# PSUM pools reopened per phase (eight single banks or the double-bank layout), attention steps regrouped two at a time with extra transpose space, and the up-projection start-up rearranged

A Trainium2 kernel in Tile, reviewed for correctness before it was run.

## The reference

~~~python
import math
import jax, jax.numpy as jnp
from jax import lax
import numpy as np
D_MODEL = 1024
BATCH = 1
SEQ = 2048
DEPTH = 1
LRU_WIDTH = D_MODEL
LRU_BLOCKS = 16
LRU_BLOCK_W = LRU_WIDTH // LRU_BLOCKS
CONV_WIDTH = 4
LRU_C = 8.0
HEAD_DIM = 64
N_Q_HEADS = 16
N_KV_HEADS = 2
GQA_GROUP = N_Q_HEADS // N_KV_HEADS
ATTN_WIDTH = N_Q_HEADS * HEAD_DIM
KV_WIDTH = N_KV_HEADS * HEAD_DIM
WINDOW = 128
BLOCK = 128
IN_WIDTH = 2 * LRU_WIDTH + ATTN_WIDTH + 2 * KV_WIDTH
MIX_WIDTH = LRU_WIDTH + ATTN_WIDTH
D_FF = 4 * D_MODEL
EPS = 1e-6
NEG_INF = -1e30
kernel_name = "hymba_rglru_swa_sink_hybrid"
def rmsnorm(x, g):
    x32 = x.astype(jnp.float32)
    y = x32 * lax.rsqrt(jnp.mean(x32 * x32, axis=-1, keepdims=True) + EPS)
    return (y * g.astype(jnp.float32)).astype(x.dtype)
def causal_depthwise_conv(x, w, b):
    t = x.shape[1]
    xp = jnp.pad(x, ((0, 0), (CONV_WIDTH - 1, 0), (0, 0)))
    y = sum(w[k] * xp[:, k:k + t] for k in range(CONV_WIDTH))
    return y + b
def rg_lru(x, w_a, b_a, w_x, b_x, lam):
    bsz, t, _ = x.shape
    xb = x.reshape(bsz, t, LRU_BLOCKS, LRU_BLOCK_W)
    gate_r = jax.nn.sigmoid(jnp.einsum('btnc,ncd->btnd', xb, w_a).reshape(bsz, t, LRU_WIDTH) + b_a)
    gate_i = jax.nn.sigmoid(jnp.einsum('btnc,ncd->btnd', xb, w_x).reshape(bsz, t, LRU_WIDTH) + b_x)
    r32 = gate_r.astype(jnp.float32)
    log_a = -LRU_C * r32 * jax.nn.softplus(-lam.astype(jnp.float32))
    a = jnp.exp(log_a)
    mult = jnp.sqrt(-jnp.expm1(2.0 * log_a))
    bterm = mult * (gate_i * x).astype(jnp.float32)
    def combine(lhs, rhs):
        a_l, b_l = lhs
        a_r, b_r = rhs
        return a_l * a_r, a_r * b_l + b_r
    _, h = lax.associative_scan(combine, (a, bterm), axis=1)
    return h.astype(x.dtype)
def sliding_window_sink_attention(q, k, v, sinks):
    bsz, t, _ = q.shape
    nb = t // BLOCK
    qb = q.reshape(bsz, nb, BLOCK, N_KV_HEADS, GQA_GROUP, HEAD_DIM)
    kb = k.reshape(bsz, nb, BLOCK, N_KV_HEADS, HEAD_DIM)
    vb = v.reshape(bsz, nb, BLOCK, N_KV_HEADS, HEAD_DIM)
    zero_blk = jnp.zeros_like(kb[:, :1])
    kp = jnp.concatenate([zero_blk, kb], axis=1)
    vp = jnp.concatenate([zero_blk, vb], axis=1)
    kwin = jnp.concatenate([kp[:, :-1], kp[:, 1:]], axis=2)
    vwin = jnp.concatenate([vp[:, :-1], vp[:, 1:]], axis=2)
    scale = 1.0 / math.sqrt(HEAD_DIM)
    scores = jnp.einsum('bnqhgd,bnkhd->bnhgqk', qb, kwin).astype(jnp.float32) * scale
    blk = jnp.arange(nb)[:, None, None]
    qpos = blk * BLOCK + jnp.arange(BLOCK)[None, :, None]
    kpos = (blk - 1) * BLOCK + jnp.arange(2 * BLOCK)[None, None, :]
    mask = (kpos <= qpos) & (kpos > qpos - WINDOW) & (kpos >= 0)
    scores = jnp.where(mask[None, :, None, None], scores, NEG_INF)
    sink = sinks.astype(jnp.float32).reshape(1, 1, N_KV_HEADS, GQA_GROUP, 1, 1)
    m = jnp.maximum(jnp.max(scores, axis=-1, keepdims=True), sink)
    p = jnp.exp(scores - m)
    denom = jnp.sum(p, axis=-1, keepdims=True) + jnp.exp(sink - m)
    probs = (p / denom).astype(v.dtype)
    out = jnp.einsum('bnhgqk,bnkhd->bnqhgd', probs, vwin)
    return out.reshape(bsz, t, ATTN_WIDTH)
def setup_inputs(seed: int = 0) -> dict:
    key = jax.random.key(seed)
    ks = jax.random.split(key, 24)
    f32 = jnp.float32
    def nrm(k, shape, scale):
        return jax.random.normal(k, shape, f32) * scale
    def gain(k, n):
        return jnp.ones((DEPTH, n), f32) + 0.02 * jax.random.normal(k, (DEPTH, n), f32)
    x = jax.random.normal(ks[0], (BATCH, SEQ, D_MODEL), f32)
    base = jax.random.uniform(ks[9], (DEPTH, LRU_WIDTH), f32, minval=0.9, maxval=0.999)
    s = base ** (1.0 / LRU_C)
    lru_lambda = jnp.log(s) - jnp.log1p(-s)
    return {
        "x": x,
        "norm_mix_g": gain(ks[1], D_MODEL),
        "w_in": nrm(ks[2], (DEPTH, D_MODEL, IN_WIDTH), D_MODEL ** -0.5),
        "conv_w": nrm(ks[3], (DEPTH, CONV_WIDTH, LRU_WIDTH), CONV_WIDTH ** -0.5),
        "conv_b": nrm(ks[4], (DEPTH, LRU_WIDTH), 0.02),
        "w_gate_a": nrm(ks[5], (DEPTH, LRU_BLOCKS, LRU_BLOCK_W, LRU_BLOCK_W), LRU_BLOCK_W ** -0.5),
        "b_gate_a": nrm(ks[6], (DEPTH, LRU_WIDTH), 0.02),
        "w_gate_x": nrm(ks[7], (DEPTH, LRU_BLOCKS, LRU_BLOCK_W, LRU_BLOCK_W), LRU_BLOCK_W ** -0.5),
        "b_gate_x": nrm(ks[8], (DEPTH, LRU_WIDTH), 0.02),
        "lru_lambda": lru_lambda,
        "attn_sinks": nrm(ks[10], (DEPTH, N_Q_HEADS), 0.5),
        "lru_out_g": gain(ks[11], LRU_WIDTH),
        "attn_out_g": gain(ks[12], ATTN_WIDTH),
        "w_out": nrm(ks[13], (DEPTH, MIX_WIDTH, D_MODEL), MIX_WIDTH ** -0.5),
        "norm_mlp_g": gain(ks[14], D_MODEL),
        "w_mlp_up": nrm(ks[15], (DEPTH, D_MODEL, D_FF), D_MODEL ** -0.5),
        "w_mlp_down": nrm(ks[16], (DEPTH, D_FF, D_MODEL), D_FF ** -0.5),
        "norm_final_g": jnp.ones((D_MODEL,), f32) + 0.02 * jax.random.normal(ks[17], (D_MODEL,), f32),
    }
def reference(x, norm_mix_g, w_in, conv_w, conv_b, w_gate_a, b_gate_a, w_gate_x, b_gate_x,
              lru_lambda, attn_sinks, lru_out_g, attn_out_g, w_out, norm_mlp_g,
              w_mlp_up, w_mlp_down, norm_final_g):
    s1 = LRU_WIDTH
    s2 = 2 * LRU_WIDTH
    s3 = s2 + ATTN_WIDTH
    s4 = s3 + KV_WIDTH
    for l in range(DEPTH):
        hn = rmsnorm(x, norm_mix_g[l])
        proj = jnp.einsum('btd,de->bte', hn, w_in[l])
        x_lru = proj[..., :s1]
        g_lru = proj[..., s1:s2]
        q = proj[..., s2:s3]
        k = proj[..., s3:s4]
        v = proj[..., s4:]
        xc = causal_depthwise_conv(x_lru, conv_w[l], conv_b[l])
        h = rg_lru(xc, w_gate_a[l], b_gate_a[l], w_gate_x[l], b_gate_x[l], lru_lambda[l])
        y_lru = h * jax.nn.gelu(g_lru, approximate=True)
        y_attn = sliding_window_sink_attention(q, k, v, attn_sinks[l])
        mixed = jnp.concatenate([rmsnorm(y_lru, lru_out_g[l]),
                                 rmsnorm(y_attn, attn_out_g[l])], axis=-1)
        x = x + jnp.einsum('bte,ed->btd', mixed, w_out[l])
        hm = rmsnorm(x, norm_mlp_g[l])
        up = jnp.einsum('btd,df->btf', hm, w_mlp_up[l])
        x = x + jnp.einsum('btf,fd->btd', jnp.square(jax.nn.relu(up)), w_mlp_down[l])
    return rmsnorm(x, norm_final_g)
_drawn_inputs = setup_inputs
def setup_inputs(seed=0):
    import zlib
    import numpy as np
    out = dict(_drawn_inputs(seed))
    spreads = {}
    factors = {'b_gate_a': 8.0,
     'b_gate_x': 8.0,
     'attn_sinks': 8.0,
     'lru_out_g': 5.394,
     'attn_out_g': 5.409,
     'norm_mlp_g': 3.805,
     'norm_final_g': 2.88}
    for name, (base, spread) in spreads.items():
        noise = np.random.default_rng([zlib.crc32(name.encode()), seed]).standard_normal(out[name].shape)
        drawn = base * np.exp(spread * noise) if base else spread * noise
        out[name] = __import__('jax').numpy.asarray(drawn.astype(out[name].dtype))
    for name, factor in factors.items():
        out[name] = (out[name] * factor).astype(out[name].dtype)
    return out
~~~

## The kernel before

This version passed the check below.

Parts that the change does not touch are left out, as marked.

~~~python
from contextlib import ExitStack
import concourse.bass as bass
import concourse.tile as tile
from concourse import mybir
from concourse.masks import make_identity
from concourse._compat import with_exitstack
F32 = mybir.dt.float32
F32R = mybir.dt.float32r
F16 = mybir.dt.float16
U32 = mybir.dt.uint32
BF16 = mybir.dt.bfloat16
AF = mybir.ActivationFunctionType
ALU = mybir.AluOpType
AX = mybir.AxisListType
PSUM = bass.MemoryType.PSUM
P = 128
SEQ = 2048
D = 1024
KT = D // P
T = 1024
NCH = SEQ // T
NT = T // P
HALF = 512
NF = 4 * D // P
HD = 64
WIN = 128
EPS = 1e-6
NEG = -1e30
PSCALE = 32768.0
V_CW, V_CB, V_BA, V_BX, V_LAM, V_LG, V_AG = 0, 4, 5, 6, 7, 8, 9
@with_exitstack
def hybrid_block_kernel(
    ctx: ExitStack,
    tc: tile.TileContext,
    x: bass.AP,
    w_in: bass.AP,
    w_out: bass.AP,
    w_up: bass.AP,
    w_down: bass.AP,
    w_gate: bass.AP,
# ... lines 41 to 46 left out
):
# ... lines 48 to 52 left out
    def chained(ins):
        if chain[0] is not None:
            tc.add_manual_dep(
# ... lines 56 to 59 left out
    def after(ins, other):
        tc.add_manual_dep(
            ins.ins, other.ins.name,
            mybir.DependencyInfo(mybir.DependencyClass.NoSync, mybir.DependencyReason.DATA),
            reason="order of work")
    def f32(ap):
        return ap.bitcast(F32)
    const = ctx.enter_context(tc.tile_pool(name="const", bufs=1))
    small = ctx.enter_context(tc.tile_pool(name="small", bufs=4))
    slots = ctx.enter_context(tc.tile_pool(name="slots", bufs=1))
    ps_stack = ExitStack()
    mmp = ps_stack.enter_context(tc.tile_pool(name="mmp", bufs=1, space=PSUM))
    hbp = ps_stack.enter_context(tc.tile_pool(name="hbp", bufs=1, space=PSUM))
    def S(tag, name, dt=F32, shape=(P, D)):
        return slots.tile(list(shape), dt, name=name, tag=tag)
    def U(i, name, dt=F32, shape=(P, D)):
        return S(f"u{i}", name, dt, shape)
    def H(n, part, kp, name, dt=F32R, shape=(P, 2, HALF)):
        return S(f"h{n * 8 + part * 4 + kp}", name, dt, shape)
    def H_TAG(n, part, kp):
        return f"h{n * 8 + part * 4 + kp}"
    turn = {"r": 0, "w": 0}
    def R(name, dt=F32, shape=(P, D)):
        turn["r"] = (turn["r"] + 1) % 4
        return S(f"r{turn['r']}", name, dt, shape)
    def W(name, dt=F32R, shape=(P, D)):
        turn["w"] = (turn["w"] + 1) % 5
        return S(f"w{turn['w']}", name, dt, shape)
    def bank(i, name, shape=(P, HALF)):
        if i < 2:
            return hbp.tile(list(shape), F32, name=name, tag="b01", bufs=2)
        return hbp.tile(list(shape), F32, name=name, tag=f"b{i}")
    def pair(i, name):
        return [bank(2 * i, name), bank(2 * i + 1, name)]
    mm_next = [0]
    def mm(name, i=None):
        if i is None:
            i = mm_next[0]
            mm_next[0] ^= 1
        return mmp.tile([P, D], F32, name=name, tag=f"mm{i}")
    def mm_halves(name, i=None):
        ps = mm(name, i)
        return [ps[:, :HALF], ps[:, HALF:]]
    X1_SLOT = (0, 1, 2, 7, 6, 3, 5, 4)
    ident = const.tile([P, P], F32, name="ident")
    make_identity(nc, ident)
    vec = const.tile([P, 10, KT], F32, name="vec")
    snk = const.tile([P, 16], F32, name="snk")
    epst = const.tile([P, 1], F32, name="epst")
    nc.gpsimd.memset(epst, EPS)
    warm = const.tile([P, 1], F32, name="warm")
    act.activation(warm, epst, AF.Sqrt)
    negt = const.tile([P, 1, P], F32, name="negt")
# ... lines 113 to 115 left out
    prevm = const.tile([P, 1, P], U32, name="prevm")
    dve.tensor_copy(prevm, negt)
    dve.memset(negt, NEG)
    kcar = const.tile([P, 2, 2, 2 * P], F32R, name="kcar")
    vcar = const.tile([P, P], F32, name="vcar")
    halo = const.tile([P, KT, 3], F32, name="halo")
    hcar = const.tile([P, KT], F32, name="hcar")
# ... lines 123 to 125 left out
    gd = const.tile([P, 2, 2, P], F32R, name="gd")
    dve.memset(f32(gd), 0.0)
    def kv_load(i):
        raw = R("wraw")
        nc.sync.dma_start(raw, w_in[KT * 3 + i])
        return raw
    def split_weight(src, at=None, eng=None, raw=None):
        if raw is None:
            raw = R("wraw")
            nc.sync.dma_start(raw, src)
        if at is None:
            hi, lo = W("whi"), W("wlo")
        else:
            hi, lo = U(at[0], "whi", F32R), U(at[1], "wlo", F32R)
        act.activation(hi, raw, AF.Copy)
        (eng or dve).tensor_tensor(lo, raw, f32(hi), op=ALU.subtract)
        return hi, lo
    def rstd_of(ss, n, nm):
        r = small.tile([P, n], F32, name="rs_" + nm, tag="rs_" + nm)
# ... lines 145 to 147 left out
    def sumsq(src, nm, ss=None):
        if ss is None:
            ss = small.tile([P, 1], F32, name="ss_" + nm, tag="ss_" + nm)
        junk = small.tile([P, D], BF16, name="junk", tag="junk", bufs=1)
# ... lines 152 to 156 left out
    def hk(parts, k):
        return parts[k // 2][:, k % 2, :]
    def norm_a(src, xn, g, nm):
        r = rstd_of(sumsq(src, nm), 1, nm)
        dve.scalar_tensor_tensor(out=xn, in0=src, scalar=r, in1=g, op0=ALU.mult, op1=ALU.mult)
# ... lines 162 to 171 left out
    def split_ps(o, hi, lo):
        act.activation(hi, o, AF.Copy)
        dve.tensor_tensor(lo, o, f32(hi), op=ALU.subtract)
    def norm_b(xns, ht, tp, banks):
        n, tt = divmod(2 * tp, NT // 2)
        ts = slice(tt * P, (tt + 2) * P)
# ... lines 178 to 191 left out
    def stage1(c):
        ht = new_h()
        xs = {}
        def load(t, g):
            xt = U(8 + t, "xt") if c == 0 else R("xt")
            r0 = c * T + t * P
            nc.sync.dma_start(xt, x[r0:r0 + P, :])
            if g is None:
                g = load_g(g_mix)
            xs[t] = xt
            return g
        def first_steps():
# ... lines 204 to 206 left out
            wr = [kv_load(i) for i in range(2)]
            for t in range(4, NT):
                load(t, g)
            for tp in range(NT // 2):
                for t in (2 * tp, 2 * tp + 1):
                    norm_a(xs[t], xs[t], g, "mix")
                ps = (pair(0, "tps") if tp == 1 else mm_halves("tps", 0)) + (
                    pair(1, "tps") if tp else mm_halves("tps", 1))
                norm_b([xs.pop(2 * tp), xs.pop(2 * tp + 1)], ht, tp, ps)
                yield wr
        def steps():
            g = None
            for t in range(2):
                g = load(t, g)
                norm_a(xs[t], xs[t], g, "mix")
            for tp in range(NT // 2):
                for t in (2 * tp + 2, 2 * tp + 3):
                    if t < NT:
                        load(t, g)
                        norm_a(xs[t], xs[t], g, "mix")
                ps = mm_halves("tps", 0) + pair(0, "tps")
                norm_b([xs.pop(2 * tp), xs.pop(2 * tp + 1)], ht, tp, ps)
                yield
        return ht, steps() if c else first_steps()
# ... lines 231 to 234 left out
    C_TAGS = ("u0", "u1", "u12")
    class Up:
        def __init__(self, c):
            self.c = c
            self.xns = {}
            self.next = (None, None)
            two = (P, 2, HALF)
            def quarter(tags):
                return [[S(tags[2 * part + q], "hm", F32R, two) for q in range(2)] for part in range(2)]
            self.quarter = quarter
            self.braw = [U(12 + kp, "braw", F32, two) for kp in range(4)]
            self.h = {"B11": quarter([H_TAG(0, p_, q) for p_ in range(2) for q in range(2)]),
                      "B21": quarter([H_TAG(1, p_, q) for p_ in range(2) for q in range(2)])}
            self.ws = {}
            self.cn = 0
        def token_tile(self, t, src, g):
            xn = S(("r1", "r3")[t % 2], "xn")
            norm_a(src, xn, g, "mlp")
            self.xns[t] = xn
            if t % 2 == 0:
                return
            banks = mm_halves("tps", 0) + mm_halves("tps", 1)
            xns = [self.xns.pop(t - 1), self.xns.pop(t)]
            os = flip2(xns, banks)
            t0 = (t - 1) % (NT // 2) * P
            ts = slice(t0, t0 + 2 * P)
            if t < NT // 2:
                for kp, o in enumerate(os):
                    act.activation(self.braw[kp][:, :, ts], o, AF.Copy)
                    hq = self.h[("B11", "B21")[kp // 2]]
                    split_ps(o, hq[0][kp % 2][:, :, ts], hq[1][kp % 2][:, :, ts])
                return
            if t == NT // 2 + 1:
                two = (P, 2, HALF)
                self.x3 = [U(q, "x3", F32, two) for q in range(2)]
                self.y2 = [U((2, 7)[q], "y2", F32, two) for q in range(2)]
                self.h["T2"] = self.quarter([H_TAG(0, p_, 2 + q) for p_ in range(2) for q in range(2)])
                self.h["B22"] = self.quarter([H_TAG(1, p_, 2 + q) for p_ in range(2) for q in range(2)])
            for q in range(2):
                o12, o22 = os[q], os[2 + q]
                t1, x3, y2 = self.braw[q][:, :, ts], self.x3[q][:, :, ts], self.y2[q][:, :, ts]
                dve.tensor_tensor(t1, o12, t1, op=ALU.subtract)
                act.activation(x3, o12, AF.Copy)
                dve.tensor_tensor(y2, o22, t1, op=ALU.subtract)
                hq = self.h["T2"]
                act.activation(hq[0][q][:, :, ts], y2, AF.Copy)
                dve.tensor_tensor(x3, o22, x3, op=ALU.subtract)
                dve.tensor_tensor(hq[1][q][:, :, ts], y2, f32(hq[0][q][:, :, ts]), op=ALU.subtract)
            hq = self.h["B22"]
            for q in range(2):
                split_ps(os[2 + q], hq[0][q][:, :, ts], hq[1][q][:, :, ts])
        def sums(self):
            def split(name, tags, raws):
                hq = self.h[name] = self.quarter(tags)
                for q in range(2):
                    act.activation(hq[0][q], raws[q], AF.Copy)
                    dve.tensor_tensor(hq[1][q], raws[q], f32(hq[0][q]), op=ALU.subtract)
            t4 = self.braw[2:]
            for q in range(2):
                dve.tensor_tensor(t4[q], t4[q], self.y2[q], op=ALU.subtract)
            split("T4", ("u16", "u17", "u18", "u19"), t4)
            split("T3", ("u6", "u3", "u5", "u4"), self.x3)
            split("T1", ("u8", "u9", "u2", "u7"), self.braw[:2])
        def weights(self, fp):
            r1, r2 = S(f"r{fp % 2}", "wraw"), S(f"r{2 + fp % 2}", "wraw")
            nc.sync.dma_start(r1, w_up[2 * fp])
            nc.sync.dma_start(r2, w_up[2 * fp + 1])
            lo, hi = slice(0, HALF), slice(HALF, D)
            a1h, a1l = W("a1h"), W("a1l")
            act.activation(a1h, r1, AF.Copy)
            dve.tensor_tensor(a1l, r1, f32(a1h), op=ALU.subtract)
            self.ws[fp] = {"A11": (a1h[:, lo], a1l[:, lo]), "A12": (a1h[:, hi], a1l[:, hi])}
            if fp != 1:
                self.weight_sums(fp, r1, r2)
            else:
                self.raws = r1, r2
        def weight_sums(self, fp, r1, r2):
            lo, hi = slice(0, HALF), slice(HALF, D)
            s12 = U(10, "s12", F32, (P, 2, HALF))
            pool.tensor_tensor(s12[:, 0], r2[:, lo], r2[:, hi], op=ALU.add)
            pool.tensor_tensor(s12[:, 1], s12[:, 0], r1[:, lo], op=ALU.subtract)
            pool.tensor_tensor(r2[:, lo], r1[:, lo], r2[:, lo], op=ALU.subtract)
            pool.tensor_tensor(r1[:, hi], r1[:, hi], s12[:, 1], op=ALU.subtract)
            s12h, s12l = W("s12h", F32R, (P, 2, HALF)), W("s12l", F32R, (P, 2, HALF))
            act.activation(s12h, s12, AF.Copy)
            dve.tensor_tensor(s12l, s12, f32(s12h), op=ALU.subtract)
            f2h, f2l = W("f2h"), U(20, "f2l", F32R)
            act.activation(f2h, r2, AF.Copy)
            dve.tensor_tensor(f2l, r2, f32(f2h), op=ALU.subtract)
            s4 = U(21, "s4", F32R, (P, 2, HALF))
            act.activation(s4[:, 0], r1[:, hi], AF.Copy)
            dve.tensor_tensor(s4[:, 1], r1[:, hi], f32(s4[:, 0]), op=ALU.subtract)
            self.ws[fp] |= {"S2": (s12h[:, 1], s12l[:, 1]), "S1": (s12h[:, 0], s12l[:, 0]),
                            "S3": (f2h[:, lo], f2l[:, lo]), "A22": (f2h[:, hi], f2l[:, hi]),
                            "S4": (s4[:, 0], s4[:, 1])}
        def prod(self, ps, fp, an, bn, first):
            w, h = self.ws[fp][an], self.h[bn]
            for k in range(KT // 2):
                ks = slice(k * P, (k + 1) * P)
                for i, (a_, b_) in enumerate(((0, 0), (0, 1), (1, 0))):
                    pe.matmul(ps, w[a_][:, ks], hk(h[b_], k), start=first and k == 0 and i == 0,
                              stop=k == KT // 2 - 1 and i == 2, skip_group_check=True)
        def hidden(self):
            self.cn += 1
            return S(C_TAGS[self.cn % 3], "hid")
        def pair(self, fp):
            pa, pb = bank(fp % 2 * 2, "pa"), bank(fp % 2 * 2 + 1, "pb")
            qr = mm("qr", fp % 2)
            pq, pr = qr[:, :HALF], qr[:, HALF:]
            lo, hi = slice(0, HALF), slice(HALF, D)
            sc = U((11, 15)[fp % 2], "sc", F32, (P, 2, HALF))
            self.prod(pa, fp, "A11", "B11", True)
            act.activation(sc[:, 0], pa, AF.Copy)
            yield
            self.prod(pb, fp, "A12", "B21", True)
            c1 = self.hidden()
            dve.tensor_tensor(c1[:, lo], pb, sc[:, 0], op=ALU.add)
            yield
            self.prod(pa, fp, "S2", "T2", False)
            act.activation(sc[:, 1], pa, AF.Copy)
            yield
            self.prod(pq, fp, "A22", "T4", True)
            yield
            self.prod(pa, fp, "S3", "T3", False)
            s3 = small.tile([P, HALF], F32, name="s3", tag="s3", bufs=1)
            act.activation(s3, pa, AF.Copy)
            c2 = self.hidden()
            dve.tensor_tensor(c2[:, lo], pq, s3, op=ALU.add)
            yield
            self.prod(pr, fp, "S1", "T1", True)
            dve.tensor_tensor(c2[:, hi], pr, s3, op=ALU.add)
            act.activation(c2, c2, AF.Relu)
            act.activation(c2, c2, AF.Square)
            yield
            self.prod(pr, fp, "S4", "B22", False)
            dve.tensor_tensor(c1[:, hi], pr, sc[:, 1], op=ALU.add)
            act.activation(c1, c1, AF.Relu)
            act.activation(c1, c1, AF.Square)
# ... lines 373 to 379 left out
            for o, y in enumerate((c1[:, lo], c2[:, hi], a12[:, 1], c2[:, lo], c1[:, hi], a4, a12[:, 0])):
                nc.sync.dma_start(actd[self.c][g][:, :, o, r * 2 * P:(r + 1) * 2 * P],
                                  y.rearrange("p (s n) -> p s n", s=2))
            yield
        def run(self, ahead=None):
            c = self.c
            first = [self.pair(0), self.pair(1)]
            for i in range(2):
                if i == 1:
                    self.weights(1)
                for _ in range(2):
                    next(first[i])
                if i == 0:
                    self.sums()
            for i in range(2):
                for n, _ in enumerate(first[i]):
                    if i == 0 and n == 1:
                        self.weight_sums(1, *self.raws)
                    if i == 1 and n == 0:
                        self.weights(2)
            steps = None
            for fp in range(2, NF // 2):
                for n, _ in enumerate(self.pair(fp)):
                    if n == 1 and fp + 1 < NF // 2:
                        self.weights(fp + 1)
                    if fp + 1 == NF // 2 and c + 1 < NCH:
                        if n == 2:
                            hn, steps = stage1(c + 1)
                        if n >= 3:
                            next(steps)
                        if n == 4:
                            self.wkv = [split_weight(w_in[KT * 3 + i], at=(16 + 2 * i, 17 + 2 * i))
                                        for i in range(2)]
                    if ahead:
                        ahead(fp, n)
            self.next = (hn, steps) if steps else (None, None)
    def new_kv():
        k = mm("kps", 1)
        return k, ((k[:, :HALF], k[:, HALF:]), pair(0, "vps"))
    hn, steps = stage1(0)
    for t, wr in enumerate(steps):
        if t == 1:
            wkv = [split_weight(None, raw=r) for r in wr]
            nc.sync.dma_start(vec, vecs)
            nc.sync.dma_start(snk, sinks)
            kps, kv_ps = new_kv()
            for i in range(2):
                proj_mm(kv_ps[i], wkv[i], hn, (0,))
    for c in range(NCH):
        ydr = [tc.dram_tile([P, T], F32, name=f"ydr{c}_{j}") for j in range(KT)]
        if c > 0:
            wkv = up.wkv
            kps, kv_ps = new_kv()
            for i in range(2):
# ... lines 434 to 456 left out
        vm = small.tile([P, 4], F32, name="vm")
# ... lines 458 to 462 left out
        usc = small.tile([P, 2], F32, name="usc")
# ... lines 464 to 482 left out
        def new_q(j):
            w = split_weight(w_in[16 + j])
            ps = mm("qps", j % 2)
            def piece(i):
                n, k = divmod(i, 4)
                proj_mm((ps[:, :HALF], ps[:, HALF:]), w, hn, (n,), (2 * k, 2 * k + 1))
            def done():
# ... lines 490 to 496 left out
                return qs
            return piece, done
        class Head:
            def __init__(self, h, q, yq):
                self.h, self.q, self.yq = h, q, yq
                self.kv = h // 8
                hh = h % 2
                self.st = U(11 + 2 * hh, "st", F32, (P, NT, P))
                self.mx = small.tile([P, NT], F32, name="mx")
                self.ls = small.tile([P, NT], F32, name="ls")
                self.pf = {}
            def scores(self, p):
                sc = bank(0, "sc", (P, 2, 2 * P))
                for i in range(2):
                    b = 2 * p + i
                    for pt in range(2):
                        pe.matmul(sc[:, i, :], self.q[:, b * P:(b + 1) * P],
                                  keys(self.kv, pt, b), start=(pt == 0), stop=(pt == 1))
                cur, prv = sc[:, :, P:], sc[:, :, :P]
                if c == 0 and p == 0:
                    dve.copy_predicated(out=cur[:, 0:1], mask=prevm, data=negt)
                    dve.copy_predicated(out=cur[:, 1:2], mask=prevm, data=prv[:, 1:2])
# ... lines 519 to 523 left out
                for i in range(2):
                    b = 2 * p + i
                    ins = act.activation(self.st[:, b, :], cur[:, i, :], AF.Exp, bias=self.mx[:, b:b + 1],
                                         accum_out=self.ls[:, b:b + 1])
                    if self.h == NH - 1:
                        chained(ins)
            def sums(self):
                es = small.tile([P, NT], F32, name="es")
                act.activation(es, self.mx, AF.Exp, bias=snk[:, self.h:self.h + 1])
                dve.tensor_tensor(self.ls, self.ls, es, op=ALU.add)
                dve.tensor_scalar(self.ls, self.ls, PSCALE, None, op0=ALU.mult)
                dve.reciprocal(self.ls, self.ls)
            def probs(self, p):
                tp = tpb[:, p % 2]
                for i in range(2):
                    pe.transpose(tp[:, i, :], self.st[:, 2 * p + i, :], ident)
                pf = U((20, 21, 12, 14)[pf_next[0] % 4], "pf", F16, (P, 3, 2, 2, P))
                pf_next[0] += 1
                act.activation(pf[:, 0, 0], tp, AF.Copy, scale=PSCALE)
                dve.scalar_tensor_tensor(out=pf[:, 0, 1], in0=tp, scalar=PSCALE, in1=pf[:, 0, 0],
                                         op0=ALU.mult, op1=ALU.subtract)
                nc.gpsimd.affine_select(out=pf[:, 1], in_=pf[:, 0], compare_op=ALU.is_gt, fill=0.0, base=0,
                                        pattern=[[0, 4], [-1, P]], channel_multiplier=1)
# ... lines 547 to 549 left out
            def values(self, p):
                pf = self.pf.pop(p)
                if p == 0:
                    self.av = bank(3, "av", (P, NT, HD))
                for i in range(2):
                    b = 2 * p + i
# ... lines 556 to 563 left out
                if p == 3:
                    rb = self.ls.unsqueeze(2).to_broadcast([P, NT, HD])
                    hh = self.h % 2
                    ins = dve.tensor_tensor(self.yq[:, :, hh * HD:(hh + 1) * HD], self.av, rb, op=ALU.mult)
                    if self.h == 3:
                        muls.append(ins)
        acca = U(19, "acca")
        tpb = bank(2, "tp", (P, 2, 2, P))
        def flip(j, yq):
            yt = U(15, "yt")
            tp = mm("ytp", j % 2)
            for b in range(NT):
                pe.transpose(tp[:, b * P:(b + 1) * P], yq[:, b, :], ident)
            act.activation(yt, tp, AF.Copy, scale=usc[:, j // 4:j // 4 + 1])
            nc.gpsimd.dma_start(ydr[j], yt)
            if j == 0:
# ... lines 580 to 586 left out
        def token_rstd(acc, nm):
            ss8 = small.tile([P, NT], F32, name="ss8" + nm)
# ... lines 589 to 594 left out
        def lru_a(j, xps):
            def vcol(i):
                return vec[:, i, j:j + 1]
            wgr = small.tile([P, 2, HD], F32, name="wgr", tag="wgr", bufs=2)
# ... lines 599 to 617 left out
        def new_x(j):
            w = split_weight(w_in[j])
            ps = mm("xps", (j + 1) % 2 if j else 0)
            def piece(i):
                proj_mm((ps[:, :HALF], ps[:, HALF:]), w, hn, (0, 1), (i,))
            return piece, lambda: lru_a(j, ps)
        def new_gate(j):
            w = split_weight(w_in[8 + j])
            if j == 0:
                ps = mm("gpps", 1)
                ps = [ps[:, :HALF], ps[:, HALF:]]
            else:
                ps = pair(0, "gpps")
            def piece(i):
                if j < KT - 1:
                    proj_mm(ps, w, hn, (0, 1), (i,))
# ... lines 634 to 636 left out
            def done():
                ge = U(10 if j == 0 else 15 if j % 2 and j < KT - 1 else 19, "ge")
                for m in range(2):
                    chained(act.activation(ge[:, m * HALF:(m + 1) * HALF], ps[m], AF.Gelu_apprx_tanh))
                return ge
            return piece, done
        def whole(new):
            piece, done = new
            for i in range(8):
                piece(i)
            return done()
        NH = 2 * KT
        qs, yqs, heads, muls = {}, {}, {}, []
        pf_next = [0]
        late = []
        piece, done = new_q(0)
        for i in range(8):
            piece(i)
        qs[0] = done()
        piece, done = new_q(1)
        for i in range(4):
            piece(i)
        lru_in = None
        for s in range(NH + 1):
            j = s // 2
            if s < NH:
                if s % 2 == 0:
                    yqs[j] = U(3 + j % 2, "yq", F32, (P, NT, P))
                heads[s] = Head(s, qs[j][s % 2], yqs[j])
            if s % 2 == 1:
                if j + 2 < KT:
                    piece, done = new_q(j + 2)
                else:
                    piece, done = (new_x if j + 2 == KT else new_gate)(0)
            for p in range(4):
                if s < NH:
                    heads[s].scores(p)
                    if p == 3:
                        heads[s].sums()
                if len(late) == 4:
                    for _ in range(2):
                        heads[late[0][0]].values(late.pop(0)[1])
                if s > 0:
                    heads[s - 1].probs(p)
                    late.append((s - 1, p))
                    if p == 3 and s % 2 == 1 and s > 1:
                        flip(j - 1, yqs[j - 1])
                piece(p if s % 2 else 4 + p)
            if s % 2 == 0:
                if j + 1 < KT:
                    qs[j + 1] = done()
                elif j + 1 == KT:
                    lru_in = done()
                else:
                    lru_in.append(done())
        for h, p in late:
            heads[h].values(p)
        flip(KT - 1, yqs[KT - 1])
        r_at = token_rstd(acca, "at")
# ... lines 696 to 699 left out
        if c == 0:
            cpos = const.tile([P, KT], F32, name="cpos")
            cneg = const.tile([P, KT], F32, name="cneg")
            c2 = const.tile([P, KT], F32, name="c2")
            lam = vec[:, V_LAM, :]
            def ctile(nm):
                return small.tile([P, KT], F32, name=nm, tag="c_" + nm, bufs=1)
# ... lines 707 to 777 left out
        for j in range(KT):
            if j == KT - 1:
                ys = new_h()
                wo = []
                for i in range(3):
                    split_at(ys, i)
                    wo.append(split_wo(i))
            lru_b(j, parts)
            if j + 1 < KT:
                parts = whole(new_x(j + 1))
                parts.append(whole(new_gate(j + 1)))
        r_lr = token_rstd(accq, "lr")
        x1 = []
        for t in range(NT):
            xt = U(X1_SLOT[t], "x1")
            r0 = c * T + t * P
            nc.gpsimd.dma_start(xt, x[r0:r0 + P, :])
            x1.append(xt)
        hm = None
        for grp in range(2):
            if grp == 1:
                ys = new_h()
# ... lines 800 to 802 left out
            for k0, kn in (((0, 3), (3, 3), (6, 2)), ((0, 4), (4, 4)))[grp]:
                wk = wo or [split_wo(grp * KT + k0 + k) for k in range(kn)]
                wo = None
                last = grp == 1 and k0 == 4
                if last:
                    g2 = load_g(g_mlp)
                    up = Up(c)
                for t in range(NT):
                    n, tt = divmod(t, NT // 2)
                    if last:
                        ps = pair(t % 2, "ops")
                    else:
                        ps = mm_halves("ops") if t % 3 else pair(0, "ops")
                    for k in range(kn):
                        yh = hk(ys[n][0], k0 + k)[:, tt * P:(tt + 1) * P]
                        ylo = hk(ys[n][1], k0 + k)[:, tt * P:(tt + 1) * P]
                        for (a_, b_) in ((yh, 0), (yh, 1), (ylo, 0)):
                            for m in range(2):
                                hs = slice(m * HALF, (m + 1) * HALF)
                                pe.matmul(ps[m], a_, wk[k][b_][:, hs],
                                          start=(k == 0 and a_ is yh and b_ == 0),
                                          stop=(k == kn - 1 and a_ is ylo))
                    for m in range(2):
                        xs_ = x1[t][:, m * HALF:(m + 1) * HALF]
                        dve.scalar_tensor_tensor(out=xs_, in0=ps[m], scalar=rr[:, t:t + 1], in1=xs_,
                                                 op0=ALU.mult, op1=ALU.add)
                    if grp == 0 and k0 == 0 and t < KT - 3:
                        split_at(ys, 3 + t)
                    if last:
                        if t == 2:
                            up.weights(0)
                        up.token_tile(t, x1[t], g2)
                        nc.scalar.dma_start(x1d[c][t * P:(t + 1) * P, :], x1[t])
        if c + 1 < NCH:
            up.run()
            hn, steps = up.next
    ACC = (H_TAG(1, 0, 3), H_TAG(0, 1, 3), "u15", "u0", "u1", "u12", "u13", "u14",
           H_TAG(1, 1, 3), "w0", "w1", "w2", "w3", "w4", "u20", "u21")
    BW = {"B11": ("u16", "u17"), "B21": ("u2", "u7"), "B22": ("u5", "u6"),
          "T1": (H_TAG(1, 0, 2), H_TAG(1, 1, 2)), "T2": ("u8", "u9"), "T3": ("u3", "u4"),
          "T4": ("u18", "u19")}
    NG = NF // 4
    NB = SEQ // HALF
    TWO = (P, 2, HALF)
# ... lines 847 to 851 left out
    class Down:
        def __init__(self, g):
            self.w, self.q, self.raw = {}, {}, {}
            self.src = w_down[4 * g:4 * g + 4].rearrange("(r i) p d -> i p r d", i=2)
        def load(self, i, j, q=nc.sync):
            b = self.q[i, j] = S(f"r{2 * i + j}", "braw", F32, TWO)
            q.dma_start(b, self.src[i][:, :, j * HALF:(j + 1) * HALF])
        def sums(self, eng=pool):
            self.eng = eng
            b11, b12, b21, b22 = (self.q[i, j] for i in range(2) for j in range(2))
            t1, t2 = S("u10", "t1", F32, TWO), S("u11", "t2", F32, TWO)
            eng.tensor_tensor(t1, b12, b11, op=ALU.subtract)
            eng.tensor_tensor(t2, b22, t1, op=ALU.subtract)
            eng.tensor_tensor(b12, b22, b12, op=ALU.subtract)
            self.raw |= {"B11": b11, "B21": b21, "B22": b22, "T1": t1, "T2": t2, "T3": b12}
        def split(self, name):
            if name == "T4":
                b21 = self.raw["B21"]
                t4 = self.raw["T4"] = b21 if "B21" in self.w else U(14, "t4", F32, TWO)
                self.eng.tensor_tensor(t4, b21, self.raw["T2"], op=ALU.subtract)
            self.w[name] = split_to(BW[name], self.raw[name], name)
    class Acts:
        NAMES = (("A11", "A22"), ("S2", "A12"), ("S3", "S4"), ("S1",))
# ... lines 875 to 878 left out
        def load(self, i):
            n = len(self.NAMES[i])
            self.raw[i] = S(H_TAG(0, i // 2, i % 2), "araw", F32, (P, n, HALF))
            nc.sync.dma_start(self.raw[i], self.src[:, 2 * i:2 * i + n, :])
        def split(self, i):
            if i < 3:
                n = 0 if i == 2 else 1
# ... lines 886 to 893 left out
    PRODS = (("A11", "B11", 0, (0,)), ("A22", "T4", 1, (2,)), ("S2", "T2", 0, (1,)),
             ("A12", "B21", 2, (0,)), ("S3", "T3", 0, (2,)), ("S4", "B22", 1, (1,)),
             ("S1", "T1", 0, (3,)))
    ENDS = (("A11", "B11", 0, (0,)), ("A22", "T4", 1, (2,)), ("S2", "T2", 0, (1,)),
            ("S1", "T1", 3, (3,)), ("S3", "T3", 0, (3, 2)), ("A12", "B21", 2, (0,)),
            ("S4", "B22", 3, (1,)))
    SPLITS = (("B11",), (), ("T2",), ("B21", "T4"), ("T3",), ("B22",), ("T1",))
    dn, ops = Down(0), Acts(0, 0)
    def ahead(fp, n):
# ... lines 903 to 915 left out
        if n == 3:
            ops.split(0)
            dn.raw["B11"] = dn.q[0, 0]
            dn.split("B11")
        if n == 4:
            dn.sums(dve)
            dn.split("T4")
        if n == 5:
            ops.split(1)
            dn.split("T2")
        if n == 6:
            dn.split("B21")
            ops.split(2)
            dn.split("T3")
            dn.split("B22")
            ops.split(3)
            dn.split("T1")
    up.run(ahead)
    ps_stack.close()
    ddp = ctx.enter_context(tc.tile_pool(name="ddp", bufs=4, space=PSUM, reuse_waits="tile"))
    g3 = load_g(g_fin)
    accs = [[S(ACC[4 * blk + q], "acc", F32, TWO) for q in range(4)] for blk in range(NB)]
    class Residual:
        def __init__(self, blk):
            c, s_ = divmod(blk, 2)
            self.blk, self.x = blk, []
            for i in range(2):
                for j in range(2):
                    b = S(f"r{2 * i + j}", "x1r", F32, TWO)
                    r0 = i * HALF + s_ * 2 * P
                    nc.sync.dma_start(b, x1d[c][r0:r0 + 2 * P, j * HALF:(j + 1) * HALF].rearrange(
                        "(i p) d -> p i d", p=P))
                    self.x.append(b)
        def add(self, n):
            a, x_ = accs[self.blk], self.x
# ... lines 951 to 964 left out
    def finish(blk, rows=(0, 1)):
        a11, a12, a21, a22 = accs[blk]
        for i in range(2):
            for h_ in rows:
# ... lines 969 to 971 left out
                for m, y in enumerate((l_, r_)):
                    hs = slice(m * HALF, (m + 1) * HALF)
                    dve.scalar_tensor_tensor(out=y[:, i, :], in0=y[:, i, :], scalar=rs, in1=g3[:, hs],
                                             op0=ALU.mult, op1=ALU.mult)
                    nc.sync.dma_start(out[r0:r0 + P, hs], y[:, i, :])
    def finish_last(blk, o):
        a11, a12, a21, a22 = accs[blk]
        ssl = small.tile([P, 2], F32, name="ssl", tag="ssl", bufs=1)
# ... lines 980 to 993 left out
    for g in range(NG):
        nxt = None
        for blk in range(NB):
# ... lines 997 to 1000 left out
            for n, (an, bn, bi, dst) in enumerate(ENDS if g + 1 == NG else PRODS):
                first = bi not in ps
                if first:
                    ps[bi] = ddp.tile([P, 2, HALF], F32, name="dd", tag="dd")
# ... lines 1005 to 1080 left out
def kernel(**inputs):
# ... lines 1082 to 1088 left out
    for name, a in _layout(inputs):
        a = _np.ascontiguousarray(a)
        arrays[f"in_{name}_dram"] = a
        args.append(nc.dram_tensor(f"in_{name}_dram", a.shape, _mybir.dt.from_np(a.dtype), kind="ExternalInput").ap())
    args.append(nc.dram_tensor("out_0_dram", (SEQ, D), _mybir.dt.float32, kind="ExternalOutput").ap())
# ... lines 1094 to 1098 left out
~~~

## The change

The change gives the output projection and MLP-up phases eight independent one-bank PSUM tags, and returns to two double-bank tiles plus four banks for the K/V, attention and RG-LRU phase. Each switch closes the old pools and opens new ones that wait tile by tile. In attention, scores and probabilities are issued two steps at a time, and odd probability steps transpose into the projection tile that is idle at that moment. In the MLP, T3 is derived from `y2` and B11 instead of a copied x3, the block sums run after both opening pairs have started, and the first weight tile of pair 1 is fetched early.

~~~diff
--- before.py
+++ after.py
@@ -66,11 +66,19 @@
         return ap.bitcast(F32)
     const = ctx.enter_context(tc.tile_pool(name="const", bufs=1))
     small = ctx.enter_context(tc.tile_pool(name="small", bufs=4))
     slots = ctx.enter_context(tc.tile_pool(name="slots", bufs=1))
-    ps_stack = ExitStack()
-    mmp = ps_stack.enter_context(tc.tile_pool(name="mmp", bufs=1, space=PSUM))
-    hbp = ps_stack.enter_context(tc.tile_pool(name="hbp", bufs=1, space=PSUM))
+    phase = [None, {}]
+    def psum(*names):
+        if phase[0]:
+            phase[0].close()
+        phase[:] = [ExitStack(), {}]
+        for name in names:
+            phase[1][name] = phase[0].enter_context(
+                tc.tile_pool(name=name, bufs=1, space=PSUM, reuse_waits="tile"))
+    def doubles():
+        psum("mmp", "hbp")
+    psum("sbp")
     def S(tag, name, dt=F32, shape=(P, D)):
         return slots.tile(list(shape), dt, name=name, tag=tag)
     def U(i, name, dt=F32, shape=(P, D)):
         return S(f"u{i}", name, dt, shape)
@@ -85,20 +93,29 @@
     def W(name, dt=F32R, shape=(P, D)):
         turn["w"] = (turn["w"] + 1) % 5
         return S(f"w{turn['w']}", name, dt, shape)
     def bank(i, name, shape=(P, HALF)):
+        if "sbp" in phase[1]:
+            return half(4 + i, name)
         if i < 2:
-            return hbp.tile(list(shape), F32, name=name, tag="b01", bufs=2)
-        return hbp.tile(list(shape), F32, name=name, tag=f"b{i}")
+            return phase[1]["hbp"].tile(list(shape), F32, name=name, tag="b01", bufs=2)
+        return phase[1]["hbp"].tile(list(shape), F32, name=name, tag=f"b{i}")
+    def half(i, name):
+        return phase[1]["sbp"].tile([P, HALF], F32, name=name, tag=f"s{i}")
     def pair(i, name):
         return [bank(2 * i, name), bank(2 * i + 1, name)]
     mm_next = [0]
     def mm(name, i=None):
         if i is None:
             i = mm_next[0]
             mm_next[0] ^= 1
-        return mmp.tile([P, D], F32, name=name, tag=f"mm{i}")
+        return phase[1]["mmp"].tile([P, D], F32, name=name, tag=f"mm{i}")
     def mm_halves(name, i=None):
+        if "sbp" in phase[1]:
+            if i is None:
+                i = mm_next[0]
+                mm_next[0] ^= 1
+            return [half(2 * i, name), half(2 * i + 1, name)]
         ps = mm(name, i)
         return [ps[:, :HALF], ps[:, HALF:]]
     X1_SLOT = (0, 1, 2, 7, 6, 3, 5, 4)
     ident = const.tile([P, P], F32, name="ident")
@@ -244,12 +261,12 @@
             self.quarter = quarter
             self.braw = [U(12 + kp, "braw", F32, two) for kp in range(4)]
             self.h = {"B11": quarter([H_TAG(0, p_, q) for p_ in range(2) for q in range(2)]),
                       "B21": quarter([H_TAG(1, p_, q) for p_ in range(2) for q in range(2)])}
-            self.ws = {}
+            self.ws, self.first = {}, {}
             self.cn = 0
         def token_tile(self, t, src, g):
-            xn = S(("r1", "r3")[t % 2], "xn")
+            xn = U(16, "xn") if t == NT - 1 else S(("r3", "r1")[t % 2], "xn")
             norm_a(src, xn, g, "mlp")
             self.xns[t] = xn
             if t % 2 == 0:
                 return
@@ -265,22 +282,22 @@
                     split_ps(o, hq[0][kp % 2][:, :, ts], hq[1][kp % 2][:, :, ts])
                 return
             if t == NT // 2 + 1:
                 two = (P, 2, HALF)
-                self.x3 = [U(q, "x3", F32, two) for q in range(2)]
+                self.t1 = [U(q, "t1", F32, two) for q in range(2)]
                 self.y2 = [U((2, 7)[q], "y2", F32, two) for q in range(2)]
                 self.h["T2"] = self.quarter([H_TAG(0, p_, 2 + q) for p_ in range(2) for q in range(2)])
                 self.h["B22"] = self.quarter([H_TAG(1, p_, 2 + q) for p_ in range(2) for q in range(2)])
             for q in range(2):
                 o12, o22 = os[q], os[2 + q]
-                t1, x3, y2 = self.braw[q][:, :, ts], self.x3[q][:, :, ts], self.y2[q][:, :, ts]
-                dve.tensor_tensor(t1, o12, t1, op=ALU.subtract)
-                act.activation(x3, o12, AF.Copy)
+                t1, y2 = self.t1[q][:, :, ts], self.y2[q][:, :, ts]
+                dve.tensor_tensor(t1, o12, self.braw[q][:, :, ts], op=ALU.subtract)
                 dve.tensor_tensor(y2, o22, t1, op=ALU.subtract)
-                hq = self.h["T2"]
-                act.activation(hq[0][q][:, :, ts], y2, AF.Copy)
-                dve.tensor_tensor(x3, o22, x3, op=ALU.subtract)
-                dve.tensor_tensor(hq[1][q][:, :, ts], y2, f32(hq[0][q][:, :, ts]), op=ALU.subtract)
+                act.activation(self.h["T2"][0][q][:, :, ts], y2, AF.Copy)
+            hq = self.h["T2"]
+            for q in range(2):
+                dve.tensor_tensor(hq[1][q][:, :, ts], self.y2[q][:, :, ts], f32(hq[0][q][:, :, ts]),
+                                  op=ALU.subtract)
             hq = self.h["B22"]
             for q in range(2):
                 split_ps(os[2 + q], hq[0][q][:, :, ts], hq[1][q][:, :, ts])
         def sums(self):
@@ -292,13 +309,20 @@
             t4 = self.braw[2:]
             for q in range(2):
                 dve.tensor_tensor(t4[q], t4[q], self.y2[q], op=ALU.subtract)
             split("T4", ("u16", "u17", "u18", "u19"), t4)
-            split("T3", ("u6", "u3", "u5", "u4"), self.x3)
-            split("T1", ("u8", "u9", "u2", "u7"), self.braw[:2])
+            t3 = self.braw[:2]
+            for q in range(2):
+                dve.tensor_tensor(t3[q], self.y2[q], t3[q], op=ALU.subtract)
+            split("T3", ("u6", "u3", "u5", "u4"), t3)
+            split("T1", ("u8", "u9", "u2", "u7"), self.t1)
+        def load_first(self, fp):
+            r1 = S(f"r{fp % 2}", "wraw")
+            nc.sync.dma_start(r1, w_up[2 * fp])
+            return r1
         def weights(self, fp):
-            r1, r2 = S(f"r{fp % 2}", "wraw"), S(f"r{2 + fp % 2}", "wraw")
-            nc.sync.dma_start(r1, w_up[2 * fp])
+            r1 = self.first.pop(fp, None) or self.load_first(fp)
+            r2 = S(f"r{2 + fp % 2}", "wraw")
             nc.sync.dma_start(r2, w_up[2 * fp + 1])
             lo, hi = slice(0, HALF), slice(HALF, D)
             a1h, a1l = W("a1h"), W("a1l")
             act.activation(a1h, r1, AF.Copy)
@@ -338,12 +362,11 @@
             self.cn += 1
             return S(C_TAGS[self.cn % 3], "hid")
         def pair(self, fp):
             pa, pb = bank(fp % 2 * 2, "pa"), bank(fp % 2 * 2 + 1, "pb")
-            qr = mm("qr", fp % 2)
-            pq, pr = qr[:, :HALF], qr[:, HALF:]
+            pq, pr = half(fp % 2 * 2, "pq"), half(fp % 2 * 2 + 1, "pr")
             lo, hi = slice(0, HALF), slice(HALF, D)
-            sc = U((11, 15)[fp % 2], "sc", F32, (P, 2, HALF))
+            sc = S("g", "sc", F32, (P, 2, HALF)) if fp == 1 else U((11, 15)[fp % 2], "sc", F32, (P, 2, HALF))
             self.prod(pa, fp, "A11", "B11", True)
             act.activation(sc[:, 0], pa, AF.Copy)
             yield
             self.prod(pb, fp, "A12", "B21", True)
@@ -388,10 +411,9 @@
                 if i == 1:
                     self.weights(1)
                 for _ in range(2):
                     next(first[i])
-                if i == 0:
-                    self.sums()
+            self.sums()
             for i in range(2):
                 for n, _ in enumerate(first[i]):
                     if i == 0 and n == 1:
                         self.weight_sums(1, *self.raws)
@@ -413,8 +435,9 @@
                     if ahead:
                         ahead(fp, n)
             self.next = (hn, steps) if steps else (None, None)
     def new_kv():
+        doubles()
         k = mm("kps", 1)
         return k, ((k[:, :HALF], k[:, HALF:]), pair(0, "vps"))
     hn, steps = stage1(0)
     for t, wr in enumerate(steps):
@@ -532,10 +555,13 @@
                 act.activation(es, self.mx, AF.Exp, bias=snk[:, self.h:self.h + 1])
                 dve.tensor_tensor(self.ls, self.ls, es, op=ALU.add)
                 dve.tensor_scalar(self.ls, self.ls, PSCALE, None, op0=ALU.mult)
                 dve.reciprocal(self.ls, self.ls)
-            def probs(self, p):
-                tp = tpb[:, p % 2]
+            def probs(self, p, free):
+                if p % 2 and free:
+                    tp = free[p // 2][:, :2 * P].rearrange("p (a n) -> p a n", a=2)
+                else:
+                    tp = tpb[:, p // 2]
                 for i in range(2):
                     pe.transpose(tp[:, i, :], self.st[:, 2 * p + i, :], ident)
                 pf = U((20, 21, 12, 14)[pf_next[0] % 4], "pf", F16, (P, 3, 2, 2, P))
                 pf_next[0] += 1
@@ -658,8 +684,9 @@
             piece(i)
         lru_in = None
         for s in range(NH + 1):
             j = s // 2
+            free = mm_halves("tp", (s + 1) // 2 % 2) if 0 < s < NH - 1 else None
             if s < NH:
                 if s % 2 == 0:
                     yqs[j] = U(3 + j % 2, "yq", F32, (P, NT, P))
                 heads[s] = Head(s, qs[j][s % 2], yqs[j])
@@ -667,22 +694,25 @@
                 if j + 2 < KT:
                     piece, done = new_q(j + 2)
                 else:
                     piece, done = (new_x if j + 2 == KT else new_gate)(0)
-            for p in range(4):
+            for p0 in (0, 2):
                 if s < NH:
-                    heads[s].scores(p)
-                    if p == 3:
+                    for p in (p0, p0 + 1):
+                        heads[s].scores(p)
+                    if p0:
                         heads[s].sums()
                 if len(late) == 4:
                     for _ in range(2):
                         heads[late[0][0]].values(late.pop(0)[1])
                 if s > 0:
-                    heads[s - 1].probs(p)
-                    late.append((s - 1, p))
-                    if p == 3 and s % 2 == 1 and s > 1:
+                    for p in (p0, p0 + 1):
+                        heads[s - 1].probs(p, free)
+                        late.append((s - 1, p))
+                    if p0 and s % 2 == 1 and s > 1:
                         flip(j - 1, yqs[j - 1])
-                piece(p if s % 2 else 4 + p)
+                for p in (p0, p0 + 1):
+                    piece(p if s % 2 else 4 + p)
             if s % 2 == 0:
                 if j + 1 < KT:
                     qs[j + 1] = done()
                 elif j + 1 == KT:
@@ -786,8 +816,9 @@
             if j + 1 < KT:
                 parts = whole(new_x(j + 1))
                 parts.append(whole(new_gate(j + 1)))
         r_lr = token_rstd(accq, "lr")
+        psum("sbp")
         x1 = []
         for t in range(NT):
             xt = U(X1_SLOT[t], "x1")
             r0 = c * T + t * P
@@ -830,8 +861,10 @@
                         split_at(ys, 3 + t)
                     if last:
                         if t == 2:
                             up.weights(0)
+                        if t == NT - 2:
+                            up.first[1] = up.load_first(1)
                         up.token_tile(t, x1[t], g2)
                         nc.scalar.dma_start(x1d[c][t * P:(t + 1) * P, :], x1[t])
         if c + 1 < NCH:
             up.run()
@@ -930,9 +963,9 @@
             dn.split("B22")
             ops.split(3)
             dn.split("T1")
     up.run(ahead)
-    ps_stack.close()
+    phase[0].close()
     ddp = ctx.enter_context(tc.tile_pool(name="ddp", bufs=4, space=PSUM, reuse_waits="tile"))
     g3 = load_g(g_fin)
     accs = [[S(ACC[4 * blk + q], "acc", F32, TWO) for q in range(4)] for blk in range(NB)]
     class Residual:
~~~

## The check

The check is the build for the chip, then a run in the instruction-level simulator with its race detector on. The run must end, and the outputs must be finite and agree with the reference within bounds. The ways it can end:

A. it passes
B. a data race: two accesses to the same memory (SBUF, PSUM or DRAM) that nothing orders, a PSUM bank conflict among them
C. a semaphore race: a wait that different increments can meet, or an increment or clear that is not ordered with a wait and can change what the wait sees
D. deadlock or hang: instructions wait on each other for ever, whether the build finds the cycle, the simulator stops, or the run times out
E. NaN or inf turns up in an output or on the way
F. wrong values: finite, but they differ from the reference by more than the check allows
G. a read of memory that was never written or still holds another tile's data, or an access out of bounds
H. the build refuses the kernel: no space, an operand or instruction that the hardware rules do not allow, or a check of the builder such as low-precision accumulation
I. the chip stops the program with an error

## The review, before the run

**PSUM space.** `sbp` has tags s0 to s7, one bank each, so 8 banks. `mmp` and `hbp` hold mm0 and mm1 (2 banks each), b01 twice, b2 and b3, also 8. `psum` closes one phase before it opens the next, so the two layouts never add up.

**Tiles across a phase switch.**
- The first `doubles()` runs in `new_kv` at t == 1. Transposes for tp 0 (s0–s3) and tp 1 (s4–s7) are already traced. Steps tp 2 and 3 fetch their banks afterwards, from mm0, b2 and b3.
- `psum("sbp")` follows `token_rstd(accq, "lr")`, after `tpb` and all LRU tiles.
- For chunk 1, `new_kv` comes after `up.run`, which takes all four stage-1 steps at n = 3..6.
- No visible caller reaches `mm` under `sbp` or `half` under `doubles`.
- The old kernel already opened `ddp` with `reuse_waits="tile"` over two-bank and one-bank tiles, so the waiting mode has a working precedent.

**Banks in the up phase.** An even pair holds s4, s5, s0, s1 and an odd pair holds s6, s7, s2, s3. Stage 1 of the next chunk runs inside fp = 15 on s0, s1, s4, s5, which is disjoint. `pq` and `pr` were already in separate banks, so `start` clears the same bits as before.

**Attention transposes.**
- At s = 2j+1, `free` is mm[(j+1)%2], `new_q(j+2)` is mm[j%2], and `flip(j-1)` is mm[(j+1)%2], issued after `probs(3)`.
- At s = 2j, `free` is mm[j%2], while the open q(j+1) is on the other tile.
- At s = 13 and 14, `free` is mm1 and `new_x(0)` is mm0. At s = 15, where `new_gate(0)` takes mm1 and flip(6) takes mm0, `free` is None.
- Without `free`, p = 0 and 1 share `tpb[:, 0]`. That is only a tracked write-after-read.
- `free[p // 2][:, :2 * P]` rearranges to [P, 2, P], all written by two transposes.

**Attention order.** `late` grows to 4, two are popped, then two `pf` tiles are written, so four `pf` slots suffice. Values of head s−2 at p = 3 still precede `flip(j - 1, ...)`.

**SBUF slots in the last projection group.**
- xn uses r3 for even t and r1 for odd t. xn5 is consumed at t = 5, so `load_first(1)` may take r1 at t = 6.
- xn7 takes u16. It depends on every t = 7 matmul, so output-projection weights held there would be released first. T4 takes u16 only after xn7.
- `self.first.pop(fp, None) or ...` tests the truth of a tile object, which should be true.

**Least trusted: the late `sums()`.**
- Pair 0's c1 takes u1, still held by `t1[1]`. Pair 1's c1 takes u12, still held by `braw[0]`. Both are written in the code before `sums()` reads the old tiles.
- A cycle would need `sums()` to depend on c1. It reads only `braw`, `y2` and `t1`, and writes `braw` in place and u16–u19, u6, u3, u5, u4, u8, u9, u2, u7. None waits on a pair.
- The scheduler can therefore run the sums first. The old code already had this inversion: c1 on u1 over `x3[1]`.
- Pair 1's `sc` on u15 would have been a real cycle: later products need T4, T4 needs `braw[3]`, and `sc` is first written earlier and gates `pa`. The move to tag `"g"` removes it, since g_mlp's last use is token tile 7.
- `load_g` is not shown. If `"g"` were a new tag, it would cost 4 KiB more in a nearly full SBUF.

**Coverage and algebra.** t1 and y2 are filled at columns 0–255 (t = 5) and 256–511 (t = 7). y2 = b22 − b12 + b11, so y2 − b11 = b22 − b12 = T3, and t1 = b12 − b11 = T1. The extra rounding is of fp32 size. The in-place T3 write follows all other reads of `braw[:2]`. Each DVE operation has at most one PSUM input.

**Semaphores.** Tile generates all of them, and no manual edge changes direction.

Chances: A 78%, B 4%, C 1%, D 7%, E 1%, F 2%, G 2%, H 5%, I 0%.

Forecast: A

## The result

The version passed the check. It also gave the right result on a Trainium2 chip.

## Why

No earlier try and no run with a part left out is shown. What follows is reasoning from the code, confirmed only as a whole by the passing check and the chip run.

**PSUM phases.** `psum` closes the old `ExitStack` before it opens new pools, so space is never counted twice. Eight `s` tags of one bank fill PSUM, and so do two `mm` tiles of two banks, two `b01` buffers, `b2` and `b3`. New pools carry `reuse_waits="tile"`, as `ddp` already did before the change.

At the first `doubles()`, tp 0 and tp 1 have already used s0 to s7. The K/V tiles then take `mm1` and both `b01` buffers. The remaining transposes use `mm_halves("tps", 0)` and `pair(1, "tps")`, which are `mm0`, `b2` and `b3`. Under `sbp`, `bank` ignores its shape argument, and the shaped calls printed (`sc`, `av`, `tp`) all belong to the attention phase. A shaped call under `sbp` would have received a plain `[P, HALF]` tile (not run).

**Next chunk inside the last pair.** Each `Up.pair` yields seven times, n = 0 to 6, and `next(steps)` fires at n = 3, 4, 5 and 6, once per transpose step. Pair 15 is odd and holds s6, s7, s2 and s3. The steps use s0, s1, s4 and s5.

**Borrowed transpose tile.** `mm_halves("tp", (s + 1) // 2 % 2)` gives parity j+1 at s = 2j+1 and parity j at s = 2j. The open projection always sits on the other parity, and `flip(j - 1, ...)` comes after the last borrowed transpose. The guard `0 < s < NH - 1` leaves out s = 0, where there are no probabilities to transpose, and s = 15 and 16. At those two the formula would give `mm0`, while `new_gate(0)` takes `mm1`, so the printed parities alone do not show that the guard is needed there. Borrowing at s = 15 or 16 was not run.

**Probability slots.** From s = 2 on, each half-step finds four entries in `late`, consumes two and adds two. Four `pf` tags therefore suffice, and each reused slot is one whose `values` call is already in the code.

**Late `sums()`.** The waiter comes first in code order. Pair 0's `c1` is written on u1, and pair 1's on u12. The holders are `t1[1]` on u1 and `braw[0]` on u12, whose last accesses come later, in `sums()`. So `c1` waits for `sums()`.

`sums()` itself touches only `braw`, `t1`, `y2` and its outputs, none of which comes from a pair. Tile may move that ready work ahead, so there is no cycle. The old code had the same shape with `c1` over `x3[1]`. Had the last read of `t1[1]` depended on pair 0's `c1`, or that of `braw[0]` on pair 1's, there would have been a cycle (not run).

Within `sums()`, T1's low parts take u2 and u7 from `y2`. They are safe because T4 and T3 read `y2` earlier.

**Early weight tile.** `load_first(1)` takes r1 after xn5, whose transposes are traced at t = 5. Tile xn6 is on r3, and xn7 moves to u16, so it does not queue behind the weight on r1. Pair 1's second raw tile then takes r3 after xn6.

**Values.** `t1` holds b12 − b11 and `y2` holds b22 − t1, so `y2` − b11 equals b22 − b12. Both column halves are filled, at t = 5 and t = 7. `braw[:2]` now stays unmodified until the in-place T3, and after that only the T3 split reads it.

**Not settled.** The body of `load_g`, the projection weights' slots and the SBUF total lie in omitted lines. Only the passing build shows that tag `"g"` fits.

## On a chip

A simulator pass alone leaves open the real engine timing. By the Trainium skill's PSUM page, two engines on one bank and quadrant at once are not arbitrated by the hardware: it raises an error and can return wrong data. This version also gave the right result on a Trainium2 chip, which covers the timing of the run made there and no other.

## The review in hindsight

The forecast was right. The step that decided it was the trace of `sums()`: "It reads only `braw`, `y2` and `t1`", so `c1` waits for `sums()` and nothing in `sums()` waits for `c1`. The parity trace of `free`, with the last trips written out, closed the second large risk.

One sentence is a real flaw: "Pair 1's `sc` on u15 would have been a real cycle". It has the same shape as `c1` on u12, which the review had just cleared. `sc` would wait for the T4 split to release `braw[3]`, but that split reads nothing that `sc` or `pa` produces. On the review's own reasoning, u15 would have delayed pair 1 until the T4 split was done. The move to `"g"` is therefore better read as removing that wait. It did not affect the forecast, and the u15 variant was not run.

## What to carry to other kernels

When work is moved so that a new tile is written, in code order, before the last reads of the tile that holds its slot, list what those later reads depend on. Where the tag has one slot, as here, it is a deadlock if one of them needs the new tile, directly or through a chain of data and slot waits. When a buffer is borrowed from a rotating tag, work out the tag for every trip, the last trips included, and place every other user of the tag in code order. When a layout changes by phase, count the banks of each layout and check which tiles stay open across each switch.
